# A change to a kernel

A Trainium2 kernel in raw Bass. Each change is traced through the code before it is run; then its result is given, and at the end why.

## The inputs

From the reference program:

~~~python
D_MODEL = 1024
BATCH = 1
SEQ = 1024
DEPTH = 2
N_EVEN = (DEPTH + 1) // 2
N_ODD = DEPTH // 2
HEAD_DIM = 64
ATTN_HEADS = D_MODEL // (2 * HEAD_DIM)
ATTN_KV_HEADS = max(1, ATTN_HEADS // 4)
WINDOW = 128
ATTN_BLOCK = 128
SSM_D_INNER = D_MODEL // 2
SSM_HEAD_DIM = 64
SSM_HEADS = SSM_D_INNER // SSM_HEAD_DIM
SSM_GROUPS = 2
SSM_D_STATE = 128
SSM_CONV = 4
SSM_CHUNK = 128
SSM_CONV_CH = SSM_D_INNER + 2 * SSM_GROUPS * SSM_D_STATE
Q_COLS = ATTN_HEADS * HEAD_DIM
KV_COLS = ATTN_KV_HEADS * HEAD_DIM
MIX_WIDTH = Q_COLS + SSM_D_INNER
IN_COLS = Q_COLS + 2 * KV_COLS + SSM_D_INNER + SSM_CONV_CH + SSM_HEADS
CONV_CH = D_MODEL
CONV_KERNEL = 31
MOE_GROUPS = 4
MOE_EXPERTS_PER_GROUP = 8
MOE_EXPERTS = MOE_GROUPS * MOE_EXPERTS_PER_GROUP
MOE_TOP_K = 2
EXPERT_FF = D_MODEL // 2
MOE_BLOCK = 128
RMS_EPS = 1e-6
LN_EPS = 1e-5
kernel_name = 'hybrid_swa_ssd_conformer_hmoe'
~~~

The reference program's inputs, by name, type and shape:

~~~text
x: float32 [1, 1024, 1024]
mix_norm_g: float32 [1, 1024]
w_in: float32 [1, 1024, 2312]
q_norm_g: float32 [1, 64]
k_norm_g: float32 [1, 64]
attn_sinks: float32 [1, 8]
ssm_conv_w: float32 [1, 4, 1024]
ssm_conv_b: float32 [1, 1024]
ssm_dt_bias: float32 [1, 8]
ssm_a_log: float32 [1, 8]
ssm_d: float32 [1, 8]
ssm_out_norm_g: float32 [1, 512]
w_out: float32 [1, 1024, 1024]
conv_norm_g: float32 [1, 1024]
conv_w_pw1: float32 [1, 1024, 2048]
conv_b_pw1: float32 [1, 2048]
conv_w_dw: float32 [1, 31, 1024]
conv_b_dw: float32 [1, 1024]
conv_ln_g: float32 [1, 1024]
conv_ln_b: float32 [1, 1024]
conv_w_pw2: float32 [1, 1024, 1024]
conv_b_pw2: float32 [1, 1024]
moe_norm_g: float32 [2, 1024]
moe_w_group: float32 [2, 1024, 4]
moe_b_group: float32 [2, 4]
moe_w_expert: float32 [2, 1024, 32]
moe_b_expert: float32 [2, 4, 8]
moe_w_gate_up: float32 [2, 32, 1024, 1024]
moe_w_down: float32 [2, 32, 512, 1024]
~~~

## The kernel

This version passes the check below. Parts that the changes do not touch are left out, as marked.

~~~python
from contextlib import ExitStack
import math
import numpy as np
import concourse.bass as bass
import concourse.mybir as mybir
from concourse.alu_op_type import AluOpType as ALU
F32 = mybir.dt.float32
I32 = mybir.dt.int32
BF16 = mybir.dt.bfloat16
ACT = mybir.ActivationFunctionType
AX = mybir.AxisListType
P = 128
D = 1024
T = 1024
NT = T // P
KD = D // P
# ... lines 17 to 29 left out
NE = NG * EG
# ... lines 31 to 37 left out
TB = 32
FIXED, FULL, LARGE = 2, 2, 14
# ... lines 40 to 42 left out
def capacities():
    n = NE - FIXED
    by_place = [3 * TB] * FIXED + [0] * n
    for nth in range(n):
        by_place[FIXED + place_of(nth)] = TB * (2 + (nth < FULL + LARGE) + (nth < FULL))
    return by_place
CAP = capacities()
class Link:
    def __init__(self, eng, sem, per=None):
        self.eng, self.sem, self.per, self.base, self.n = eng, sem, per, 0, 0
    def begin(self, turn):
        if self.per is not None and self.n:
            assert self.n == self.per, (self.n, self.per)
        self.base, self.n = turn * self.per, 0
    def __call__(self, ins):
        self.n += 1
        ins.then_inc(self.sem, 1)
        self.eng.wait_ge(self.sem, self.base + self.n)
# ... lines 61 to 82 left out
class Trunk:
    def __init__(self, nc, ins, out):
        self.nc, self.i, self.out = nc, ins, out
    def build(self):
        nc = self.nc
        with ExitStack() as ctx:
# ... lines 89 to 95 left out
            self.ps = ctx.enter_context(nc.psum_tensor("ps", [P, 8, 512], F32))
# ... lines 97 to 99 left out
            self.hbuf = nc.dram_tensor("h_rows", (T, D), F32).ap()
            self.ybuf = nc.dram_tensor("y_rows", (2 * T, D), F32).ap()
            self.dma_sems = [{n: ctx.enter_context(nc.semaphore(f"{n}_{layer}")) for n in (
                "table_made", "gathered0", "gathered1", "stored0", "stored1", "stored2", "stored3",
                "over_gathered", "over_stored")} for layer in range(2)]
# ... lines 105 to 115 left out
    I = k.i
# ... lines 117 to 123 left out
def mixer(k):
    nc, x, ident, upper, ones, mhalf, ps = k.nc, k.x, k.ident, k.upper, k.ones, k.mhalf, k.ps
    I = k.i
    G_IN, CONV_B, CONV_W, G_SSM, G_QK, ROWS = 0, 1, 2, 6, 7, 8
    with ExitStack() as ctx:
        sb = lambda name, shape, dt=F32: ctx.enter_context(nc.sbuf_tensor(name, shape, dt))
        sem = semaphores(nc, ctx)
# ... lines 131 to 208 left out
        dve_link, act_link, pool_link = sem("dve_link"), sem("act_link"), sem("pool_link")
# ... lines 210 to 236 left out
        def _(pool):
# ... lines 238 to 243 left out
            pool.affine_select(out=ident[:], in_=ident[:], compare_op=ALU.not_equal, fill=1.0, base=0,
                               pattern=[[-1, P]], channel_multiplier=1).then_inc(ident_ready, 1)
            pool.affine_select(out=upper[:], in_=upper[:], compare_op=ALU.is_ge, fill=0.0, base=0,
# ... lines 247 to 257 left out
            aff = dict(fill=NEG, base=0, pattern=[[-1, P]], channel_multiplier=1)
# ... lines 259 to 261 left out
            seen = dict(fill=NEG, base=0, pattern=[[1, P]], channel_multiplier=-1)
            pool.affine_select(out=mask[:, 1, 0:P], in_=mask[:, 1, 0:P], compare_op=ALU.is_gt, **seen).then_inc(consts, 1)
# ... lines 264 to 281 left out
            def dt_and_rows(c, p):
# ... lines 283 to 285 left out
                pool.tensor_tensor(ua[:], upper[:, :].unsqueeze(1).to_broadcast([P, NS, P]),
                                   a[:, :].unsqueeze(2).to_broadcast([P, NS, P]), ALU.mult).then_inc(ua_ready, 1)
# ... lines 288 to 293 left out
            def turn(c, p, nxt, nxt2, it):
                link.base, link.n = c * TURN_LINKS_POOL + first, 0
                pool.wait_ge(dec_ready, c + 1)
                pool.wait_ge(cb_out, c + 1)
                pool.tensor_tensor(mt[:, 0:4, :], dec[:, 0:4, :], cbm[:, 0:1, :].to_broadcast([P, 4, P]), ALU.mult).then_inc(mt_ready, 1)
                pool.tensor_tensor(mt[:, 4:8, :], dec[:, 4:8, :], cbm[:, 1:2, :].to_broadcast([P, 4, P]), ALU.mult).then_inc(mt_ready, 1)
                pool.wait_ge(xb_out, 2 * c + 2)
                pool.tensor_tensor(xde[:], xdt[:], se[:, 1, :].unsqueeze(2).to_broadcast([P, NS, DH]), ALU.mult).then_inc(xde_ready, 1)
# ... lines 302 to 321 left out
        def _(act):
# ... lines 323 to 408 left out
            def turn(c, p, nxt, nxt2, it):
                link.base, link.n = 2 * c + 2, 0
# ... lines 411 to 436 left out
        def _(dve):
            def normalise(c, p):
                dve.tensor_scalar(hn[:, :].unsqueeze(1), x[:, at(c), :], rstd[:, at(c)], None, ALU.mult).then_inc(hn_ready, 1)
            def hT_evacuate(c, p):
                dve.wait_ge(hn_turned, c + 1)
                for half in range(2):
                    dve.tensor_tensor(hT[:, 4 * half:4 * half + 4, :], ps[:, TR + half, :].rearrange("p (k t) -> p k t", k=4),
                                      par[:, 4 * half:4 * half + 4, G_IN:G_IN + 1].to_broadcast([P, 4, P]), ALU.mult).then_inc(hT_ready, 1)
            def qk_norm(c):
                dve.wait_ge(qk_squared, 2 * c + 2)
                dve.tensor_reduce(qk_ss[:, 0:NH], sq_q.rearrange("p (h d) -> p h d", d=DH), AX.X, ALU.add).then_inc(qk_summed, 1)
                dve.tensor_reduce(qk_ss[:, NH:NH + NKV], sq_k.rearrange("p (h d) -> p h d", d=DH), AX.X, ALU.add).then_inc(qk_summed, 1)
                dve.wait_ge(qk_rstd, c + 1)
                dve.tensor_tensor(qn[:].rearrange("p (h d) -> p h d", d=DH), q_raw[:].rearrange("p (h d) -> p h d", d=DH),
                                  qk_r[:, 0:8].unsqueeze(2).to_broadcast([P, NH, DH]), ALU.mult).then_inc(qk_normed, 1)
                for g in range(NKV):
                    ins = dve.tensor_scalar(kd[:, g, :, :], kvd[:, g * DH:(g + 1) * DH].unsqueeze(1).to_broadcast([P, 2, DH]),
# ... lines 454 to 471 left out
            link = Link(dve, dve_link)
# ... lines 473 to 475 left out
            turned = ps[:, S4, 0:KD * ROWS].rearrange("p (k n) -> p k n", k=KD)
            dve.tensor_copy(par[:, :, 0:G_QK], turned[:, :, 0:G_QK]).then_inc(par_ready, 1)
            dve.tensor_copy(par[:, 0:2, G_QK:ROWS], turned[:, 0:2, G_QK:ROWS]).then_inc(par_ready, 1)
# ... lines 479 to 489 left out
            def scores(c, p, g):
                dve.wait_ge(scored, 2 * c + g + 1)
                for b in range(2):
                    dve.tensor_tensor(s[:, g, 2 * b:2 * b + 2, :], ps[:, S4 + b, :].rearrange("p (j q) -> p j q", j=2),
                                      mask[:, p:p + 1, :].to_broadcast([P, 2, 2 * P]), ALU.add).then_inc(s_masked, 1)
                dve.wait_ge(s_masked, 4 * c + 2 * g + 2)
                dve.tensor_reduce(m[:, g, :], s[:, g, :, :], AX.X, ALU.max).then_inc(s_out, 1)
# ... lines 497 to 502 left out
            def yT_evacuate(c):
# ... lines 504 to 507 left out
                dve.tensor_tensor(yT[:, 4:8, :], ps[:, TR + 1, :].rearrange("p (k t) -> p k t", k=4),
                                  par[:, 4:8, G_SSM:G_SSM + 1].to_broadcast([P, 4, P]), ALU.mult).then_inc(yT_ready, 1)
# ... lines 510 to 514 left out
            def turn(c, p, nxt, nxt2, it):
                link.base, link.n = c * TURN + BEFORE, 0
# ... lines 517 to 527 left out
                dve.tensor_tensor(cbm[:], ps[:, B6, 0:256].rearrange("p (g l) -> p g l", g=2),
                                  upper[:, :].unsqueeze(1).to_broadcast([P, 2, P]), ALU.mult).then_inc(cb_out, 1)
# ... lines 530 to 532 left out
                link(dve.tensor_tensor(xskip[:].rearrange("p (h d) -> p h d", d=DH), xs, d_skip[:].unsqueeze(2).to_broadcast([P, NS, DH]), ALU.mult))
                dve.tensor_tensor(xdt[:], xs, dt[:, p, :].unsqueeze(2).to_broadcast([P, NS, DH]), ALU.mult).then_inc(xb_out, 1)
# ... lines 535 to 538 left out
                for g, bank in ((0, B7), (1, B6)):
                    rows = ps[:, bank, :].rearrange("p (h l) -> p h l", h=4)
                    dve.tensor_copy(sm[:, 2, 4 * g:4 * g + 4].unsqueeze(2), rows[:, :, P - 1:P]).then_inc(dve_link, 1)
# ... lines 542 to 545 left out
                dve.wait_ge(dve_link, link.base + link.n)
# ... lines 547 to 557 left out
                for g in range(2):
                    heads = lambda ap: ap.rearrange("p (j b d) -> p b j d", b=2, d=DH)
                    dve.tensor_tensor(heads(ycat[:, 256 * g:256 * g + 256]), heads(ps[:, S4, 256 * g:256 * g + 256]),
                                      rden[:, g, :].rearrange("p (b j) -> p b j", b=2).unsqueeze(3).to_broadcast([P, 2, 2, DH]),
                                      ALU.mult).then_inc(pv_out, 1)
                dve.wait_ge(y_done, c + 1)
                bc = lambda ap: ap.unsqueeze(2).to_broadcast([P, NS, DH])
# ... lines 565 to 739 left out
def moe(k, layer):
    nc, x, ident, upper, ones, mhalf, ps, I = k.nc, k.x, k.ident, k.upper, k.ones, k.mhalf, k.ps, k.i
    PAD = 1 << 16
    w_router, b_router, g_moe, gates = k.w_router[layer], k.b_router[layer], k.g_moe[layer], k.gates
    g_exp = k.g_exp[layer]
    blocks_of = [(q, tl) for q in range(NE) for tl in range(CAP[q] // TB)]
    first_of = [next(n for n, b in enumerate(blocks_of) if b[0] == q) for q in range(NE)]
    last_of = [first_of[q] + CAP[q] // TB - 1 for q in range(NE)]
    NB = len(blocks_of)
    NSORT = NE - FIXED
    with ExitStack() as ctx:
        sb = lambda name, shape, dt=F32: ctx.enter_context(nc.sbuf_tensor(f"{name}{layer}", shape, dt))
        sem = semaphores(nc, ctx, str(layer))
# ... lines 753 to 756 left out
        def early(shape):
            n = math.prod(shape[1:])
            b = 0 if used[0] + n <= KD * 2 * FF else 1
            flat = third[b][:, used[b]:used[b] + n]
            used[b] += n
            assert used[1] <= KF * D
            if len(shape) == 2:
                return flat
            names = "abc"[:len(shape) - 1]
            return flat.rearrange(f"p ({' '.join(names)}) -> p {' '.join(names)}", **dict(zip(names, shape[1:])))
# ... lines 767 to 769 left out
        hidx = sb("hidx", [P, NE], I32)
        yidx = sb("yidx", [P, P // TB, NE], I32)
        ss, rstd = sb("m_ss", [P, NT]), sb("m_rstd", [P, NT])
        h = early([P, 4, D])
        xT = sb("xT", [P, 2, KD, P])
        L = early([P, NT, NR])
        strict = early([P, P])
        desc = sb("desc", [P, NE])
        eid = sb("eid", [P, NE])
        pos_row = early([P, P])
# ... lines 780 to 783 left out
        slot_ids = sb("slot_ids", [P, 2, NT], I32)
        slot_next = sb("slot_next", [P, 2 * NT])
        pad = sb("pad", [P, MAX_OVER], I32)
        scan_mask = early([P, NE, NT + 1])
        gm, gw, wm = sb("gm", [P, NT]), sb("gw", [P, NT]), sb("wm", [P, NT])
        ge, go = sb("ge", [P, NT, NG]), sb("go", [P, NT, NG])
        E, W = early([P, NT, NE]), early([P, NT, NE])
        M = early([P, 2, NT, NE])
        M_flat = M[:, :, :, :].rearrange("p j i e -> p (j i) e")
        Msel = early([P, 2, NT, NE])
        Msel_flat = Msel[:, :, :, :].rearrange("p j i e -> p (j i) e")
        both = early([P, NE, NT + 1])
        top = [sb("top1_", [P, NT]), sb("top2_", [P, NT])]
        ex, den = sb("ex", [P, NT]), sb("m_den", [P, NT])
        pre = early([P, NE, NT + 1])
        rank = early([P, NE, NT])
        rank_sel, place_sel = early([P, 2 * NT]), early([P, 2 * NT])
        key = early([P, NE])
        cmp = early([P, NE, NE])
        nth = early([P, NSORT])
        up_to = early([P, NSORT])
        place = early([P, NE])
        V = early([P, 2 * NT, NE])
        R = early([P, 2 * NT, P])
# ... lines 808 to 813 stand in the diff
        cap_e, excess = early([P, NE]), early([P, NE])
        extra, incl, shift, oe = sb("extra", [P, NE]), sb("incl", [P, NE]), sb("shift", [P, NE]), sb("oe", [P, MAX_OVER])
        one_row = sb("one_row", [P, NE])
        pos, posf = sb("pos", [P, 2 * NT], I32), sb("posf", [P, 2 * NT])
        xg = sb("xg", [P, 2, D])
        sg = sb("sg", [P, 2, P])
        hh = sb("hh", [P, 2, P])
        hhT = sb("hhT", [P, 2, P])
        y = sb("my", [P, 4, D // 4])
        over_y = R[:, 0:NT, :].rearrange("p n t -> p (n t)")
        over_hh = R[:, NT:NT + KF, :]
        over_sg = R[:, NT + KF:2 * NT, :].rearrange("p n t -> p (n t)")
        over_slot = sb("over_slot", [P, 1], I32)
        over_h = sb("over_h", [P, 1])
        over_ih = sb("over_ih", [P, 1], I32)
        squared, rstd_ready, h_ready, x_turned, x_copied = sem("m_squared"), sem("m_rstd_ready"), sem("m_h_ready"), sem("m_turned"), sem("m_copied")
        h_stored = [sem(f"h_stored{n}_") for n in range(4)]
        scaled, routed, consts = sem("m_scaled"), sem("m_routed"), sem("m_consts")
# ... lines 832 to 837 stand in the diff
        wd_loaded = [sem(f"wd_loaded{p}_") for p in range(3)]
        zeroed = sem("zeroed")
        gathered = [k.dma_sems[layer][f"gathered{n}"] for n in range(2)]
        stored = [k.dma_sems[layer][f"stored{n}"] for n in range(4)]
        turned, xT_ready, gu_done, silu_ready, hh_ready = sem("e_turned"), sem("xT_ready"), sem("gu_done"), sem("silu_ready"), sem("hh_ready")
        hhT_ready, d_done, y_ready = sem("hhT_ready"), sem("d_done"), sem("e_y_ready")
        o_gathered, o_stored = k.dma_sems[layer]["over_gathered"], k.dma_sems[layer]["over_stored"]
        o_idx, o_index, o_turned, o_xT, o_gu, o_silu, o_hh, o_d, o_y, o_w = (sem(n) for n in (
            "o_idx", "o_index", "o_turned", "o_xT", "o_gu", "o_silu", "o_hh", "o_d", "o_y", "o_w"))
        waited, sp_waited = sem("e_waited"), sem("sp_waited")
        if layer == 1:
            y_loaded = [sem(f"y_loaded{i}_") for i in range(NT)]
            x_sum, out_done = sem("x_sum"), sem("out_done")
        w_gu = I["moe_w_gate_up"][layer].rearrange("e (p k) n -> e p k n", p=P)
        w_down = I["moe_w_down"][layer].rearrange("e (p k) n -> e p k n", p=P)
        y_quarters = k.ybuf.rearrange("t (g n) -> (t g) n", g=4)
        LOGITS, TABLE, RANKS, TOTALS, SPREAD = 4, 5, 6, 7, 0
        TRN, GU, Y = 0, 2, 6
        GATE, UP, DOWN = 2, 3, 4
        def load_gate_up(sp, e, p):
            sp.dma_start(wgu[:, p, :, :], w_gu[at(e)].rearrange("a p k n -> p (a k) n")).then_inc(gu_loaded[p], 16)
        def load_down(sp, e, p):
            sp.dma_start(wd[:, p, :, :], w_down[at(e)].rearrange("a p k n -> p (a k) n")).then_inc(wd_loaded[p], 16)
        def turns_over(eng, turn):
            n = eng.value_load(n_over[0:1, 0:1], min_val=0, max_val=MAX_OVER)
            with eng.If(n > 0):
                with eng.Fori(0, n) as j:
                    turn(j)
# ... lines 866 to 878 stand in the diff
                if q == 2:
                    sp.wait_ge(over_ready, 1)
                    for n in range(4):
                        sp.wait_ge(h_stored[n], 16 * NT // 4)
                else:
                    sp.wait_ge(gu_done, last_of[q - 3] + 1)
                load_gate_up(sp, e, q % 3)
# ... lines 886 to 891 stand in the diff
                sp.wait_ge(stored[n], 16 * len(range(n, NB, 4)))
            sp.wait_ge(table_made, 16 * 2 * NT)
            sp.wait_ge(over_ready, 1)
            def over(j):
                sp.dma_start(over_slot[:], k.token_slot[bass.ds(j * P, P), :]).then_inc(o_idx, 16)
                e = sp.value_load(over_expert[0:1, at(j)], min_val=0, max_val=NE - 1)
                sp.dma_start(wgu[:, 0, :, :], w_gu[at(e)].rearrange("a p k n -> p (a k) n")).then_inc(o_w, 16)
                sp.dma_start(wd[:, 0, :, :], w_down[at(e)].rearrange("a p k n -> p (a k) n")).then_inc(o_w, 16)
                sp.wait_ge(o_stored, j * 16 + 16)
                sp.sem_inc(sp_waited, 1)
            turns_over(sp, over)
            if layer == 1:
                for i in range(NT):
                    for j in range(2):
                        sp.dma_start(wgu[:, j, i, :], k.ybuf[j * T + i * P:j * T + (i + 1) * P, :]).then_inc(y_loaded[i], 16)
                for i in range(NT):
                    sp.wait_ge(x_sum, 2 * i + 2)
                    sp.dma_start(k.out[0, i * P:(i + 1) * P, :], x[:, i, :]).then_inc(out_done, 16)
                sp.wait_ge(out_done, 16 * NT)
        @block.scalar
        def _(act):
            junk = y[:, :, :].rearrange("p a n -> p (a n)")
            for i in range(NT):
# ... lines 915 to 918 left out
            for i in range(NT):
                if i >= 4:
                    act.wait_ge(h_stored[i % 4], 16 * (i // 4))
                act.activation(h[:, i % 4, :].rearrange("q (k p) -> q k p", k=KD), x[:, i, :].rearrange("q (p k) -> q k p", k=KD),
                               ACT.Copy, scale=rstd[:, i:i + 1]).then_inc(h_ready, 1)
                act.wait_ge(h_ready, i + 1)
# ... lines 925 to 951 left out
        def _(pool):
            link = Link(pool, pool_link)
            pool.memset(pad[:], PAD).then_inc(consts, 1)
            pool.memset(xg[:], 0.0).then_inc(zeroed, 1)
            pool.wait_ge(k.router_loaded, 16 * 6 * (layer + 1))
            pool.tensor_tensor(w_router[:, :, :], w_router[:, :, :], g_moe[:, :].unsqueeze(2).to_broadcast([P, KD, NR]), ALU.mult).then_inc(scaled, 1)
# ... lines 958 to 965 left out
            link(pool.affine_select(out=strict[:], in_=strict[:], compare_op=ALU.is_gt, fill=0.0, base=0,
                                    pattern=[[1, P]], channel_multiplier=-1))
            link(pool.iota(iota_i[:], [[1, P]], base=0, channel_multiplier=0))
            link(pool.iota(slot_ids[:], [[T, 2], [P, NT]], base=0, channel_multiplier=1))
            link(pool.tensor_copy(eid[:], iota_i[:, 0:NE]))
            link(pool.tensor_copy(place[:, 0:FIXED], iota_i[:, 0:FIXED]))
            link(pool.iota(iota_i[:], [[TB // 2, 2], [TB, P // TB], [1, TB // 2]], base=0, channel_multiplier=0))
            link(pool.tensor_copy(pos_row[:], iota_i[:]))
            link(pool.tensor_copy(slot_next[:], slot_ids[:].rearrange("p j i -> p (j i)")))
            link(pool.tensor_scalar(slot_next[:], slot_next[:], 1.0, None, ALU.add))
            link(pool.tensor_tensor(fold[:], ident[:, 0:NE], ident[:, NE:2 * NE], ALU.add))
            for g in range(2, P // NE):
                link(pool.tensor_tensor(fold[:], fold[:], ident[:, NE * g:NE * g + NE], ALU.add))
            link(pool.memset(quarter_f[:], 0.0))
            for g in range(1, 4):
                link(pool.affine_select(out=quarter_f[:, g:g + 1], in_=ones[:, 0:1], compare_op=ALU.is_ge, fill=0.0, base=-TB * g,
                                        pattern=[[0, 1]], channel_multiplier=1))
            link(pool.tensor_tensor(quarter[:], quarter_f[:, 1:2], quarter_f[:, 2:3], ALU.add))
            link(pool.tensor_tensor(quarter[:], quarter[:], quarter_f[:, 3:4], ALU.add))
            link(pool.tensor_scalar(quarter[:], quarter[:], 4.0, None, ALU.subtract))
            pool.tensor_scalar(desc[:], eid[:], -1.0, float(NE), ALU.mult, ALU.add).then_inc(consts, 1)
            last_h, last_y, last_slot = pool.to_reg(T - 1), pool.to_reg(8 * T - 1), pool.to_reg(MAX_OVER * P - 1)
            last_row = pool.to_reg(2 * T - 1)
            def gather(q):
                pool.indirect_dma_start(out=xg[:, q % 2, :], out_offset=None, in_=k.hbuf,
                                        in_offset=bass.IndirectOffsetOnAxis(ap=hidx[:, q:q + 1], axis=0),
                                        bounds_check=last_h, oob_is_err=False).then_inc(gathered[q % 2], 16)
            def scatter(n):
                q, tl = blocks_of[n]
                pool.wait_ge(y_ready, n + 1)
                pool.indirect_dma_start(out=y_quarters, out_offset=bass.IndirectOffsetOnAxis(ap=yidx[:, tl, q:q + 1], axis=0),
                                        in_=y[:, n % 4, :], in_offset=None, bounds_check=last_y,
                                        oob_is_err=False).then_inc(stored[n % 4], 16)
            def over_slots(n):
                pool.indirect_dma_start(out=k.token_slot, out_offset=bass.IndirectOffsetOnAxis(ap=pos[:, n:n + 1], axis=0),
                                        in_=slot_ids[:, n // NT, n % NT:n % NT + 1], in_offset=None, bounds_check=last_slot,
                                        oob_is_err=False).then_inc(table_made, 16)
            pool.wait_ge(zeroed, 1)
# ... lines 1004 to 1019 stand in the diff
                        pool.wait_ge(over_ready, 1)
                    over_slots(q - 4)
            def over(j):
                pool.wait_ge(o_index, j * 2 + 2)
                pool.sem_inc(waited, 1)
                pool.indirect_dma_start(out=xg[:, 0, :], out_offset=None, in_=k.hbuf,
                                        in_offset=bass.IndirectOffsetOnAxis(ap=over_ih[:, 0:1], axis=0),
                                        bounds_check=last_h, oob_is_err=False).then_inc(o_gathered, 16)
                pool.wait_ge(o_y, j * 2 + 2)
                pool.sem_inc(waited, 1)
                pool.indirect_dma_start(out=k.ybuf, out_offset=bass.IndirectOffsetOnAxis(ap=over_slot[:, 0:1], axis=0),
                                        in_=over_y, in_offset=None, bounds_check=last_row,
                                        oob_is_err=False).then_inc(o_stored, 16)
            turns_over(pool, over)
        @block.tensor
        def _(pe):
            def turn_x(i):
                if i >= 2:
                    pe.wait_ge(x_copied, 2 * i - 2)
                for j in range(KD):
                    mm = pe.transpose(ps[:, 2 * (i % 2) + j // 4, (j % 4) * P:(j % 4 + 1) * P], x[:, i, j * P:(j + 1) * P], ident[:])
                mm.then_inc(x_turned, 1)
            def route(i):
                pe.wait_ge(x_copied, 2 * i + 2)
                for j in range(KD):
                    mm = pe.matmul(ps[:, LOGITS, i * NR:(i + 1) * NR], xT[:, i % 2, j, :], w_router[:, j, :], start=(j == 0), stop=(j == KD - 1))
                mm.then_inc(routed, 1)
            for i in range(NT):
                turn_x(i)
                if i == 1:
                    pe.wait_ge(scaled, 1)
                if i:
                    route(i - 1)
            route(NT - 1)
            pe.wait_ge(both_ready, 1)
            pe.wait_ge(consts, 2)
            pe.matmul(ps[:, TOTALS, 0:NE * (NT + 1)], ones[:], both[:].rearrange("p e i -> p (e i)"), start=True, stop=True).then_inc(ranked, 1)
            pe.matmul(ps[:, RANKS, 0:NE * NT].rearrange("p (e i) -> p e i", i=NT), strict[:], both[:, :, 1:NT + 1], start=True, stop=True).then_inc(ranked, 1)
            for n in range(2 * NT):
                if n % NT == 0:
                    pe.wait_ge(rows_ready, n // NT + 1)
                g = n % 4
# ... lines 1062 to 1071 stand in the diff
                    columns = ps[:, TRN + j // 4, (j % 4) * P:(j % 4 + 1) * P]
                    if by_rank:
                        columns = columns.rearrange("p (b h t) -> p h b t", h=2, t=TB // 2)
                    mm = pe.transpose(columns, xg[:, buf, j * P:(j + 1) * P], ident[:])
                mm.then_inc(done, 1)
            def turn_expert(q):
                pe.wait_ge(gathered[q % 2], 16 * (q // 2 + 1))
                if q:
                    pe.wait_ge(xT_ready, 2 * q)
                turn_tokens(q % 2, turned)
            def gate_up(n):
                q, tl = blocks_of[n]
                if tl == 0:
                    pe.wait_ge(xT_ready, 2 * q + 2)
                    pe.wait_ge(gu_loaded[q % 3], 16 * (q // 3 + 1))
                if n >= 2:
                    pe.wait_ge(hh_ready, n - 1)
                for j in range(KD):
                    for g in range(4):
                        mm = pe.matmul(ps[TB * g:TB * g + TB, GU + n % 2, 0:2 * P].rearrange("p (a f) -> p a f", a=2),
                                       xT[:, q % 2, j, TB * tl:TB * tl + TB],
                                       wgu[:, q % 3, j, :].rearrange("p (a f) -> p a f", a=2)[:, :, P * g:P * g + P],
                                       start=(j == 0), stop=(j == KD - 1))
                mm.then_inc(gu_done, 1)
            def down(n):
                q, tl = blocks_of[n]
                pe.wait_ge(hhT_ready, n + 1)
                if tl == 0:
                    pe.wait_ge(wd_loaded[q % 3], 16 * (q // 3 + 1))
                if n >= 2:
                    pe.wait_ge(y_ready, n - 1)
                for j in range(KF):
                    for g in range(4):
# ... lines 1105 to 1111 stand in the diff
                gate_up(n)
                if n >= 1:
                    down(n - 1)
                if tl == 0 and q + 1 < NE:
                    turn_expert(q + 1)
            down(NB - 1)
            def over(j):
                pe.wait_ge(o_gathered, j * 16 + 16)
                turn_tokens(0, o_turned, by_rank=False)
                pe.wait_ge(o_xT, j * 2 + 2)
                pe.wait_ge(o_w, j * 32 + 32)
                for f in range(2 * KF):
                    for i in range(KD):
                        mm = pe.matmul(ps[:, GATE + f // KF, (f % KF) * P:(f % KF + 1) * P],
                                       wgu[:, 0, i, :].rearrange("p (a f k) -> p a k f", a=2, k=KF)[:, f // KF, f % KF, :], xT[:, 0, i, :],
                                       start=(i == 0), stop=(i == KD - 1))
                mm.then_inc(o_gu, 1)
                pe.wait_ge(o_hh, j + 1)
                for half in range(2):
                    for i in range(KF):
                        mm = pe.matmul(ps[:, DOWN + half, :], over_hh[:, i, :], wd[:, 0, i, 512 * half:512 * half + 512],
                                       start=(i == 0), stop=(i == KF - 1))
                mm.then_inc(o_d, 1)
# ... lines 1135 to 1137 left out
        def _(dve):
            link = Link(dve, dve_link)
            tt, ts, stt = dve.tensor_tensor, dve.tensor_scalar, dve.scalar_tensor_tensor
# ... lines 1141 to 1144 left out
            by_group = lambda ap: ap.unsqueeze(2).to_broadcast([P, NT, NG])
            by_expert = lambda ap: ap.unsqueeze(2).to_broadcast([P, NT, NE])
            in_tiles = lambda ap, n: ap.unsqueeze(1).to_broadcast([P, NT, n])
            by_slot = lambda ap, n: ap.unsqueeze(2).to_broadcast([P, 2 * NT, n])
            in_slots = lambda ap, n: ap.unsqueeze(1).to_broadcast([P, 2 * NT, n])
# ... lines 1150 to 1152 left out
            link(tt(L[:], ps[:, LOGITS, 0:NT * NR].rearrange("p (i n) -> p i n", i=NT), rstd[:, :].unsqueeze(2).to_broadcast([P, NT, NR]), ALU.mult))
            link(tt(L[:], L[:], in_tiles(b_router[:], NR), ALU.add))
            G = L[:, :, 0:NG]
            link(dve.tensor_reduce(gm[:], G, AX.X, ALU.max))
            tt(ge[:], G, by_group(gm[:]), ALU.subtract).then_inc(ge_in, 1)
            link(tt(go[:], G, by_group(gm[:]), ALU.is_equal))
            link(tt(go[:], go[:], in_tiles(desc[:, 0:NG], NG), ALU.mult))
            link(dve.tensor_reduce(wm[:], go[:], AX.X, ALU.max))
            link(tt(go[:], go[:], by_group(wm[:]), ALU.is_equal))
            link(ts(go[:], go[:], 1.0, -NEG, ALU.subtract, ALU.mult))
            link(tt(E[:].rearrange("p i (g e) -> p i g e", g=NG), L[:, :, NG:NR].rearrange("p i (g e) -> p i g e", g=NG),
                    go[:].unsqueeze(3).to_broadcast([P, NT, NG, EG]), ALU.add))
            for j in range(2):
                link(dve.tensor_reduce(top[j][:], E[:], AX.X, ALU.max))
                link(tt(W[:], E[:], by_expert(top[j][:]), ALU.is_equal))
                link(tt(W[:], W[:], in_tiles(desc[:], NE), ALU.mult))
                link(dve.tensor_reduce(wm[:], W[:], AX.X, ALU.max))
                link(tt(M[:, j, :, :], W[:], by_expert(wm[:]), ALU.is_equal))
                if j == 0:
                    link(stt(out=E[:], in0=M[:, 0, :, :], scalar=2 * NEG, in1=E[:], op0=ALU.mult, op1=ALU.add))
            tt(both[:, :, 1:NT + 1].rearrange("p e i -> p i e"), M[:, 0, :, :], M[:, 1, :, :], ALU.add).then_inc(both_ready, 1)
            tt(ex[:], top[1][:], top[0][:], ALU.subtract).then_inc(ex_in, 1)
            dve.wait_ge(ranked, 1)
            link(dve.tensor_tensor_scan(pre[:].rearrange("p e i -> p (e i)"), scan_mask[:].rearrange("p e i -> p (e i)"),
                                        ps[:, TOTALS, 0:NE * (NT + 1)], 0.0, ALU.mult, ALU.add))
            counts = pre[:, :, NT]
# ... lines 1179 to 1220 stand in the diff
            ts(yidx[:], yf[:], quarter[:, 0:1], None, ALU.add).then_inc(y_index, 1)
            def xT_evacuate(p, tokens, out):
                for half in range(2):
                    tt(xT[:, p, 4 * half:4 * half + 4, 0:tokens], ps[:, TRN + half, :].rearrange("p (k t) -> p k t", k=4)[:, :, 0:tokens],
                       g_exp[:, 4 * half:4 * half + 4].unsqueeze(2).to_broadcast([P, 4, tokens]), ALU.mult).then_inc(out, 1)
            by_k = lambda ap: ap.rearrange("q (f k) -> q k f", k=KF)
            def hidden(n):
                dve.wait_ge(silu_ready, n + 1)
                tt(hh[:, n % 2, :].rearrange("q (k f) -> q k f", k=KF), by_k(sg[:, n % 2, :]), by_k(ps[:, GU + n % 2, P:2 * P]), ALU.mult).then_inc(hh_ready, 1)
                dve.wait_ge(hh_ready, n + 1)
                if n >= 2:
                    dve.wait_ge(d_done, n - 1)
                dve.transpose(hhT[:, n % 2, :], hh[:, n % 2, :]).then_inc(hhT_ready, 1)
            def sort_weights():
                link(tt(cmp[:], eid[:, :].unsqueeze(2).to_broadcast([P, NE, NE]), place[:, :].unsqueeze(1).to_broadcast([P, NE, NE]), ALU.is_equal))
                link(tt(cmp[:], cmp[:], eid[:, :].unsqueeze(1).to_broadcast([P, NE, NE]), ALU.mult))
                link(dve.tensor_reduce(order_f[:], cmp[:], AX.X, ALU.add))
                dve.tensor_copy(order[:], order_f[:]).then_inc(order_ready, 1)
            def weigh_choices():
                dve.wait_ge(ex_out, 1)
                dve.wait_ge(ge_out, 1)
                link(dve.tensor_reduce(gw[:], ge[:], AX.X, ALU.add))
                link(dve.reciprocal(gw[:], gw[:]))
                link(ts(den[:], ex[:], 1.0, None, ALU.add))
                link(dve.reciprocal(den[:], den[:]))
                link(tt(gates[:, 0, :], gw[:], den[:], ALU.mult))
                link(tt(gates[:, 1, :], gates[:, 0, :], ex[:], ALU.mult))
            def count_overflow():
                cap = cap_e[:, FIXED:NE]
                dve.memset(cap_e[:, 0:FIXED], float(CAP[0])).then_inc(dve_link, 1)
                link.n += 1
                link(ts(cap, nth[:], float(FULL + LARGE), float(TB), ALU.is_lt, ALU.mult))
                link(ts(up_to[:], nth[:], float(FULL), float(TB), ALU.is_lt, ALU.mult))
                link(tt(cap, cap, up_to[:], ALU.add))
                link(ts(cap, cap, float(2 * TB), None, ALU.add))
                link(tt(excess[:], counts, cap_e[:], ALU.subtract))
                link(ts(extra[:], excess[:], 0.0, None, ALU.is_gt))
                for j in range(1, T // P):
                    link(stt(out=extra[:], in0=excess[:], scalar=float(j * P), in1=extra[:], op0=ALU.is_gt, op1=ALU.add))
            def place_overflow():
                link(dve.tensor_tensor_scan(incl[:], one_row[:], extra[:], 0.0, ALU.mult, ALU.add))
                link(dve.tensor_copy(n_over[:], incl[:, NE - 1:NE]))
                link(tt(cmp[:], incl[:].unsqueeze(1).to_broadcast([P, MAX_OVER, NE]), eid[:].unsqueeze(2).to_broadcast([P, MAX_OVER, NE]), ALU.is_le))
                link(dve.tensor_reduce(oe[:], cmp[:], AX.X, ALU.add))
                link(ts(oe[:], oe[:], float(NE - 1), None, ALU.min))
                link(dve.tensor_copy(over_expert[:], oe[:]))
                link(tt(shift[:], incl[:], extra[:], ALU.subtract))
                link(stt(out=shift[:], in0=shift[:], scalar=float(P), in1=cap_e[:], op0=ALU.mult, op1=ALU.subtract))
            def index_overflow():
                link(tt(E[:], rank[:].rearrange("p e i -> p i e"), in_tiles(cap_e[:], NE), ALU.is_lt))
                link(tt(W[:], rank[:].rearrange("p e i -> p i e"), in_tiles(shift[:], NE), ALU.add))
                link(stt(out=W[:], in0=E[:], scalar=float(PAD), in1=W[:], op0=ALU.mult, op1=ALU.add))
                for j in range(2):
                    link(tt(Msel[:, j, :, :], M[:, j, :, :], W[:], ALU.mult))
                link(dve.tensor_reduce(posf[:], Msel_flat, AX.X, ALU.add))
# ... lines 1276 to 1278 left out
            dve.wait_ge(turned, 1)
            xT_evacuate(0, CAP[0], xT_ready)
            count_overflow()
            for n in range(NB):
                q, tl = blocks_of[n]
                hidden(n)
                if tl == 0 and q + 1 < NE:
                    dve.wait_ge(turned, q + 2)
# ... lines 1287 to 1293 left out
            def over(j):
                dve.wait_ge(o_idx, j * 16 + 16)
                ts(over_h[:], over_slot[:], float(T), float(-T), ALU.is_ge, ALU.mult).then_inc(o_index, 1)
                dve.wait_ge(o_index, j * 2 + 1)
                tt(over_ih[:], over_slot[:], over_h[:], ALU.add).then_inc(o_index, 1)
# ... lines 1299 to 1301 left out
                tt(over_hh[:, :, :].rearrange("p k t -> p (k t)"), over_sg, ps[:, UP, :], ALU.mult).then_inc(o_hh, 1)
            turns_over(dve, over)
            for i in range(NT if layer == 1 else 0):
                dve.wait_ge(y_loaded[i], 32)
                for j in range(2):
                    stt(out=x[:, i, :], in0=wgu[:, j, i, :], scalar=gates[:, j, i:i + 1], in1=x[:, i, :],
# ... lines 1308 to 1311 left out
def load_conformer_rows(k, sp):
    I = k.i
    for at0, name, n in ((0, "conv_w_dw", TAPS), (C_GAIN, "conv_norm_g", 1), (C_BA, "conv_b_pw1", 2),
                         (C_BDW, "conv_b_dw", 1), (C_LNG, "conv_ln_g", 1), (C_LNB, "conv_ln_b", 1)):
        src = I[name][0] if n == TAPS else I[name].rearrange("a (n d) -> (a n) d", d=D)
        for half in range(2):
            sp.dma_start(k.c_rows[C_ROWS * half + at0:C_ROWS * half + at0 + n, :], src[:, D // 2 * half:D // 2 * half + D // 2]).then_inc(k.rows_loaded, 16)
def conformer(k):
    nc, x, ident, mhalf, ps, I = k.nc, k.x, k.ident, k.mhalf, k.ps, k.i
    PE_TAPS = (6, 2)
    CT = D // P
    HALF = T // 2
# ... lines 1324 to 1328 left out
    with ExitStack() as ctx:
        sb = lambda name, shape, dt=F32: ctx.enter_context(nc.sbuf_tensor(name, shape, dt))
        sem = semaphores(nc, ctx)
        w_pw2 = sb("w_pw2", [P, KD, D])
        conv = sb("conv", [P, CT, T])
        hT = sb("c_hT", [P, KD, T])
        u = sb("u", [P, CT, HALO + T])
# ... lines 1336 to 1350 left out
        turned, hT_low, hT_high, pool_link = sem("c_turned"), sem("hT_low"), sem("hT_high"), sem("c_pool_link")
# ... lines 1352 to 1371 left out
        def _(sp):
            for i in range(NT):
                sp.dma_start(y0[:, i, :], k.ybuf[i * P:(i + 1) * P, :]).then_inc(y_loaded[i], 16)
                sp.dma_start(y1[:, i, :], k.ybuf[T + i * P:T + (i + 1) * P, :]).then_inc(y_loaded[i], 16)
# ... lines 1376 to 1386 left out
        def _(pe):
            def turn_x(i):
# ... lines 1389 to 1395 left out
                mm.then_inc(turned, 1)
# ... lines 1397 to 1485 left out
        def _(act):
# ... lines 1487 to 1497 left out
            def spread(i):
                act.wait_ge(rstd_ready, i + 1)
                if i >= 2:
                    act.wait_ge(turned, i - 1)
                act.activation(scale[:, i % 2, :], ident[:], ACT.Copy, scale=rstd[:, i:i + 1]).then_inc(scale_ready, 1)
            def hT_evacuate(i):
                act.wait_ge(turned, i + 1)
# ... lines 1505 to 1535 left out
            for i in range(NT):
                square(i)
                if i >= 1:
                    spread(i - 1)
# ... lines 1540 to 1543 left out
            spread(NT - 1)
# ... lines 1545 to 1560 left out
        def _(pool):
# ... lines 1562 to 1567 left out
            pool.wait_ge(turned, NT)
# ... lines 1569 to 1577 left out
        def _(dve):
# ... lines 1579 to 1585 left out
            def hT_evacuate(i):
                dve.wait_ge(turned, i + 1)
                dve.tensor_tensor(hT[:, 0:4, i * P:(i + 1) * P], ps[:, TURN1 + 2 * (i % 2), :].rearrange("p (k t) -> p k t", k=4),
                                  par[:, 0:4, C_GAIN:C_GAIN + 1].to_broadcast([P, 4, P]), ALU.mult).then_inc(hT_low, 1)
# ... lines 1590 to 1659 left out
def kernel(**inputs):
# ... lines 1661 to 1668 left out
    out = nc.dram_tensor("out", (1, T, D), F32, kind="ExternalOutput").ap()
# ... lines 1670 to 1672 left out
~~~

## The check

Each version is built for the chip and then run in the instruction-level simulator with its race detector on. The run must end, and the outputs must be finite and agree with the reference within bounds. A version can fail by a data race, a semaphore race, a deadlock, NaN or inf, wrong values, a read of memory that it has not written, or a refusal by the build. The simulator fills memory that was never written with NaN and refuses most reads of bytes that still belong to an earlier tile.

## Change 1, to the kernel above

~~~diff
--- before.py
+++ after.py
@@ -808,6 +808,7 @@
         tabT = early([P, P])
         tabT_rows = early([P, P // TB, P])
         fold = sb("fold", [P, NE])
+        fold_sorted, place_col = early([P, NE]), early([P, 1])
         empty, wrap, hf = early([P, NE]), early([P, NE]), early([P, NE])
         empty_y, yf = early([P, P // TB, NE]), early([P, P // TB, NE])
         order_f = early([P, NE])
@@ -832,6 +833,7 @@
         ge_in, ge_out, ex_in, ex_out = sem("ge_in"), sem("ge_out"), sem("ex_in"), sem("ex_out")
         both_ready, ranked, rows_ready, tabled = sem("both_ready"), sem("ranked"), sem("rows_ready"), sem("tabled")
         tab_ready, spread, h_index, y_index, order_ready = sem("tab_ready"), sem("spread"), sem("h_index"), sem("y_index"), sem("order_ready")
+        fold_ready = sem("fold_ready")
         over_ready, padded, table_made = sem("over_ready"), sem("padded"), k.dma_sems[layer]["table_made"]
         dve_link, pool_link = sem("m_dve_link"), sem("m_pool_link")
         gu_loaded = [sem(f"gu_loaded{p}_") for p in range(3)]
@@ -866,13 +868,13 @@
         block = ctx.enter_context(nc.Block())
         @block.sync
         def _(sp):
-            for p in range(FIXED):
-                load_gate_up(sp, p, p)
-                load_down(sp, p, p)
+            load_gate_up(sp, 0, 0)
+            load_down(sp, 0, 0)
             sp.wait_ge(consts, 1)
             sp.dma_start(k.token_slot.rearrange("(p n) a -> p (n a)", p=P), pad[:]).then_inc(padded, 16)
-            if layer == 0:
-                load_conformer_rows(k, sp)
+            sp.wait_ge(h_ready, NT)
+            load_gate_up(sp, 1, 1)
+            load_down(sp, 1, 1)
             sp.wait_ge(order_ready, 1)
             for q in range(FIXED, NE):
                 e = sp.value_load(order[0:1, q:q + 1], min_val=0, max_val=NE - 1)
@@ -886,6 +888,8 @@
                 if q > 2:
                     sp.wait_ge(d_done, last_of[q - 3] + 1)
                 load_down(sp, e, q % 3)
+            if layer == 0:
+                load_conformer_rows(k, sp)
             sp.wait_ge(gu_done, NB)
             sp.wait_ge(d_done, NB)
             for n in range(4):
@@ -1004,16 +1008,20 @@
             for n in range(4):
                 pool.wait_ge(h_stored[n], 16 * NT // 4)
             pool.wait_ge(h_index, 1)
-            for q in range(2):
+            for q in range(FIXED):
                 gather(q)
+            pool.wait_ge(h_index, 2)
+            pool.wait_ge(turned, 1)
+            pool.wait_ge(gathered[0], 16)
+            gather(2)
             pool.wait_ge(y_index, 1)
             for q in range(NE):
-                if q + 2 < NE:
-                    pool.wait_ge(turned, q + 1)
-                    pool.wait_ge(gathered[q % 2], 16 * (q // 2 + 1))
-                    gather(q + 2)
                 for n in range(first_of[q], last_of[q] + 1):
                     scatter(n)
+                    if n == first_of[q] and q + 3 < NE:
+                        pool.wait_ge(turned, q + 2)
+                        pool.wait_ge(gathered[(q + 1) % 2], 16 * ((q + 1) // 2 + 1))
+                        gather(q + 3)
                 if 4 <= q < 4 + 2 * NT:
                     if q == 4:
                         pool.wait_ge(padded, 16)
@@ -1062,10 +1070,12 @@
                 mm = pe.matmul(ps[NE * g:NE * g + NE, TABLE, 0:P], V[:, n, :], R[:, n, :], start=(n < 4), stop=(n >= 2 * NT - 4))
             mm.then_inc(tabled, 1)
             pe.wait_ge(tab_ready, 1)
-            pe.matmul(ps[:, SPREAD, 0:NE], tabT[:], fold[:], start=True, stop=True).then_inc(spread, 1)
+            pe.matmul(ps[:, SPREAD, 0:FIXED], tabT[:], fold[:, 0:FIXED], start=True, stop=True).then_inc(spread, 1)
             pe.wait_ge(tab_ready, 3)
+            pe.wait_ge(fold_ready, 1)
+            pe.matmul(ps[:, TOTALS, 0:NE], tabT[:], fold_sorted[:], start=True, stop=True).then_inc(spread, 1)
             for b in range(P // TB):
-                mm = pe.matmul(ps[:, RANKS, b * NE:(b + 1) * NE], tabT_rows[:, b, :], fold[:], start=True, stop=True)
+                mm = pe.matmul(ps[:, RANKS, b * NE:(b + 1) * NE], tabT_rows[:, b, :], fold_sorted[:], start=True, stop=True)
             mm.then_inc(spread, 1)
             def turn_tokens(buf, done, by_rank=True):
                 for j in range(KD):
@@ -1105,7 +1115,6 @@
                         mm = pe.matmul(ps[TB * g:TB * g + TB, Y + n % 2, 0:D // 4], hhT[:, n % 2, TB * j:TB * j + TB],
                                        wd[:, q % 3, j, D // 4 * g:D // 4 * g + D // 4], start=(j == 0), stop=(j == KF - 1))
                 mm.then_inc(d_done, 1)
-            pe.wait_ge(h_index, 1)
             turn_expert(0)
             for n in range(NB):
                 q, tl = blocks_of[n]
@@ -1179,42 +1188,43 @@
             dve.wait_ge(ranked, 2)
             tt(rank[:], ps[:, RANKS, 0:NE * NT].rearrange("p (e i) -> p e i", i=NT), pre[:, :, 0:NT], ALU.add).then_inc(dve_link, 1)
             link.n += 1
+            link(tt(V[:, 0:NT, :], M[:, 0, :, :], rank[:].rearrange("p e i -> p i e"), ALU.mult))
+            link(tt(V[:, NT:2 * NT, :], M[:, 1, :, :], rank[:].rearrange("p e i -> p i e"), ALU.mult))
+            link(dve.tensor_reduce(rank_sel[:], V[:], AX.X, ALU.add))
+            link(tt(V[:], M_flat, by_slot(slot_next[:], NE), ALU.mult))
+            for j in range(2):
+                tt(R[:, NT * j:NT * j + NT, :], pos_row[:, :].unsqueeze(1).to_broadcast([P, NT, P]),
+                   rank_sel[:, NT * j:NT * j + NT].unsqueeze(2).to_broadcast([P, NT, P]), ALU.is_equal).then_inc(rows_ready, 1)
             link(stt(out=key[:], in0=counts, scalar=float(NE), in1=desc[:], op0=ALU.mult, op1=ALU.add))
             late = key[:, FIXED:NE]
             link(tt(cmp[:, 0:NSORT, 0:NSORT], late.unsqueeze(1).to_broadcast([P, NSORT, NSORT]), late.unsqueeze(2).to_broadcast([P, NSORT, NSORT]), ALU.is_gt))
+            dve.wait_ge(tabled, 1)
+            dve.tensor_copy(tabT[:], ps[:, TABLE, 0:P]).then_inc(tab_ready, 1)
             link(dve.tensor_reduce(nth[:], cmp[:, 0:NSORT, 0:NSORT], AX.X, ALU.add))
+            def row_index(tab, q0, q1):
+                ts(empty[:, q0:q1], tab, 0.0, float(PAD), ALU.is_equal, ALU.mult).then_inc(dve_link, 1)
+                link.n += 1
+                link(ts(wrap[:, q0:q1], tab, float(T), float(-T), ALU.is_gt, ALU.mult))
+                link(stt(out=hf[:, q0:q1], in0=tab, scalar=-1.0, in1=empty[:, q0:q1], op0=ALU.add, op1=ALU.add))
+                tt(hidx[:, q0:q1], hf[:, q0:q1], wrap[:, q0:q1], ALU.add).then_inc(h_index, 1)
+            dve.wait_ge(spread, 1)
+            row_index(ps[:, SPREAD, 0:FIXED], 0, FIXED)
+            for half in range(2):
+                dve.tensor_copy(tabT_rows[:].rearrange("p b (g h t) -> p h b g t", h=2, t=TB // 2)[:, half, :, :, :],
+                                ps[:, TABLE, half * P // 2:(half + 1) * P // 2].rearrange("p (b t) -> p b t", t=TB // 2).unsqueeze(2)
+                                .to_broadcast([P, P // TB, 4, TB // 2])).then_inc(tab_ready, 1)
             late_place = place[:, FIXED:NE]
             link(ts(up_to[:], nth[:], 2.0, None, ALU.mult))
             link(stt(out=late_place, in0=nth[:], scalar=float(TURNS), in1=up_to[:], op0=ALU.add, op1=ALU.min))
             link(ts(up_to[:], nth[:], float(LAST_FULL), None, ALU.is_ge))
             link(stt(out=up_to[:], in0=nth[:], scalar=float(1 - 2 * LAST_FULL - TURNS), in1=up_to[:], op0=ALU.add, op1=ALU.mult))
             link(stt(out=late_place, in0=late_place, scalar=float(FIXED), in1=up_to[:], op0=ALU.add, op1=ALU.add))
-            tt(Msel_flat, M_flat, in_slots(place[:], NE), ALU.mult).then_inc(dve_link, 1)
-            link.n += 1
-            link(tt(V[:, 0:NT, :], M[:, 0, :, :], rank[:].rearrange("p e i -> p i e"), ALU.mult))
-            link(tt(V[:, NT:2 * NT, :], M[:, 1, :, :], rank[:].rearrange("p e i -> p i e"), ALU.mult))
-            dve.tensor_reduce(rank_sel[:], V[:], AX.X, ALU.add).then_inc(dve_link, 1)
-            link.n += 1
-            link(dve.tensor_reduce(place_sel[:], Msel_flat, AX.X, ALU.add))
-            link(tt(V[:], in_slots(eid[:], NE), by_slot(place_sel[:], NE), ALU.is_equal))
-            link(tt(V[:], V[:], by_slot(slot_next[:], NE), ALU.mult))
-            for j in range(2):
-                tt(R[:, NT * j:NT * j + NT, :], pos_row[:, :].unsqueeze(1).to_broadcast([P, NT, P]),
-                   rank_sel[:, NT * j:NT * j + NT].unsqueeze(2).to_broadcast([P, NT, P]), ALU.is_equal).then_inc(rows_ready, 1)
-            dve.wait_ge(tabled, 1)
-            dve.tensor_copy(tabT[:], ps[:, TABLE, 0:P]).then_inc(tab_ready, 1)
-            for half in range(2):
-                dve.tensor_copy(tabT_rows[:].rearrange("p b (g h t) -> p h b g t", h=2, t=TB // 2)[:, half, :, :, :],
-                                ps[:, TABLE, half * P // 2:(half + 1) * P // 2].rearrange("p (b t) -> p b t", t=TB // 2).unsqueeze(2)
-                                .to_broadcast([P, P // TB, 4, TB // 2])).then_inc(tab_ready, 1)
-            dve.wait_ge(spread, 1)
-            tab = ps[:, SPREAD, 0:NE]
-            ts(empty[:], tab, 0.0, float(PAD), ALU.is_equal, ALU.mult).then_inc(dve_link, 1)
-            link.n += 1
-            link(ts(wrap[:], tab, float(T), float(-T), ALU.is_gt, ALU.mult))
-            link(stt(out=hf[:], in0=tab, scalar=-1.0, in1=empty[:], op0=ALU.add, op1=ALU.add))
-            tt(hidx[:], hf[:], wrap[:], ALU.add).then_inc(h_index, 1)
+            link(tt(fold_sorted[:], fold[:], place[:], ALU.mult))
+            link(dve.tensor_reduce(place_col[:], fold_sorted[:], AX.X, ALU.add))
+            ts(fold_sorted[:], eid[:], place_col[:, 0:1], None, ALU.is_equal).then_inc(fold_ready, 1)
             dve.wait_ge(spread, 2)
+            row_index(ps[:, TOTALS, FIXED:NE], FIXED, NE)
+            dve.wait_ge(spread, 3)
             rows = ps[:, RANKS, 0:P // TB * NE].rearrange("p (b e) -> p b e", e=NE)
             link(ts(empty_y[:], rows, 0.0, float(PAD), ALU.is_equal, ALU.mult))
             link(stt(out=yf[:], in0=rows, scalar=4.0, in1=empty_y[:], op0=ALU.mult, op1=ALU.add))
~~~

### Trace

1. The diff, hunk by hunk.
 - Allocation: `fold_sorted` ([P, 32]) and `place_col` ([P, 1]) from `early`.
 - Semaphore `fold_ready` is added.
 - SP: expert 1's weights now load after `h_ready` reaches NT; `load_conformer_rows` moves behind the expert loop.
 - Pool: `gather(2)` goes before `y_index`; the loop issues `gather(q + 3)` after the first scatter of q.
 - PE: the SPREAD matmul shrinks to 2 columns. A new matmul into TOTALS uses `fold_sorted`, as do the RANKS matmuls. The `h_index` wait before `turn_expert(0)` goes.
 - DVE: V, `rank_sel` and R move ahead of `key`; `row_index` runs twice; `fold_sorted` is built; `Msel` and `place_sel` work is removed.

2. Space: does `early` still fit? The third buffers hold 8192 and 4096 floats. Walking the printed calls: h 4096, L 288, strict and pos_row 256, scan_mask 288, E and W 512, M 512, Msel 512, both 288, pre 288, rank 256, the two selectors 32, key 32 reach 7360. `cmp` (1024) goes to buffer 1. nth, up_to and place bring buffer 0 to 7452, V to 7964, R goes to buffer 1 (3072). tabT gives 8092, tabT_rows puts buffer 1 at 3584, fold_sorted and place_col give 8125, empty and wrap 8189. hf, empty_y, yf, order_f, cap_e and excess end buffer 1 at 3968, under 4096. Lines 780 to 783 may hold more `early` calls and are left out; the printed sum fits.

3. Meaning of the new table. V is now `M_flat * slot_next`, by expert id, so TABLE row 32g + e holds expert e's slots. `place_col[p]` is the sum over e of `fold[p, e] * place[p, e]`, which is place[p % 32], since `fold` has its one at e = p % 32. `fold_sorted[p, q]` is 1 where q equals that place. For experts 0 and 1 place is the identity, so `fold[:, 0:FIXED]` serves. Columns 2 to 31 come from TOTALS. The values agree with the sorted layout.

4. SP: can the later load of expert 1 stall? `h_ready` gets one increment per tile from ScalarE, 8 in all, and ScalarE's waits there are on `h_stored` and on its own `h_ready` increments, neither of which depends on SP's expert 1 load in the printed lines. No stall is visible.

5. Pool: does the gather order close a cycle? `gather(2)` waits for `turned` 1, which needs only `gather(0)`. At q = 0, `scatter(0)` waits `y_ready` 1. PE issues gate_up(0), turn_expert(1) (needs gather 1), gate_up(1), then down(0). Then gather(3) waits `turned` 2 and `gathered[1]` at 16, and buffer 3 % 2 = 1 has been turned. Middle, q = 10: gather(13) into buffer 1 waits `turned` 12, expert 11 turned out of buffer 1, and `gathered[1]` at 96, the sixth odd gather (experts 1, 3, 5, 7, 9, 11). Last trip, q = 28 issues gather(31). No cycle.

6. Does the removed `pe.wait_ge(h_index, 1)` let `turn_expert(0)` overwrite SPREAD (bank 0, also TRN) while VectorE reads it? PE waits `gathered[0]` at 16; Pool issued that gather only after `h_index` 1; that increment sits on the hidx instruction, issued after the `link` waits of wrap and hf, the last readers. The order holds transitively.

7. TOTALS and RANKS overwritten too early? PE waits `fold_ready`, incremented by a VectorE instruction behind the linked scan (TOTALS) and, through later links, behind the rank add (RANKS). Closed. `tab_ready` 3 covers tabT and both halves of tabT_rows.

8. The moved VectorE block, with its neighbours. The lines now in order are:
 `tt(rank[:], ps[:, RANKS, ...], pre[:, :, 0:NT], ALU.add).then_inc(dve_link, 1)`
 `link.n += 1`
 `link(tt(V[:, 0:NT, :], M[:, 0, :, :], rank[:]..., ALU.mult))`
 Does anything wait for rank before V reads it? `Link.__call__` receives an instruction already issued as its argument; it does `self.n += 1`, `ins.then_inc(self.sem, 1)`, and only then `self.eng.wait_ge(...)`. With the link at n = k before the rank add, the rank add raises `dve_link` to k + 1, `link.n += 1` only counts, V is issued, and the wait for k + 2 follows V. Between the write of `rank` and its read there is no wait at all; the preceding `dve.wait_ge(ranked, 2)` concerns PE.

9. Could the in-order VectorE queue close it? The Trainium skill's VectorE page says the DRAIN does not make a same-engine read after write safe and that a semaphore or an intervening op removes the stale read; a tail of the previous output was measured stale. Here V is the very next op and reads all 256 elements of `rank` per partition, the last ones included.

10. Is the uncounted form harmless elsewhere? Before the change, the instruction after the rank add was `link(stt(out=key[:], in0=counts, ..., in1=desc[:]...))`, which does not touch `rank`; its trailing wait covered both. In `row_index`, `empty` is followed by `wrap`, which reads only `tab` and writes another buffer; `hf` reads `empty` after wrap's wait. In `count_overflow`, the memset of columns 0 to 1 is followed by a write of columns 2 to 31. So each other use puts an independent instruction next; the moved V is dependent.

11. The rest of the block: the second V half, `rank_sel`, the rewrite of V, and R each follow a `link` wait on their inputs. `place_col` follows the linked `fold_sorted` product, and the in-place rewrite of `fold_sorted` follows the linked reduce. `fold` and `eid` were written by Pool before the second `consts` increment, which PE awaited before `ranked`.

12. Weighing: space, meaning, gathers and PSUM reuse close on the printed lines. Step 8 does not: `rank` is written and read by adjacent VectorE instructions with nothing ordering them, on every schedule and in both layers. The race detector should report it before values are compared. Forecast: a data race on `rank`.

Verdict before the run: it fails with a data race (chance of passing: 5 in 100).

### Result

The version failed with a data race.

~~~text
RaceCondition: Single-core race (core 0)
READ(wgu0) without proper synchronization with prior op WRITE(wgu0) which is DVE instruction #731, but this READ is only synchronized with DVE instructions through #730.
Prior Instruction I-9935 : DVE TensorTensor wait:S[ranked0]>=2 out=[dt.float32@wgu0_set+23424:[[24576, 128], [1, 256]]] in=[dt.float32@ps_set+3072:[[4096, 128], [1, 256]], dt.float32@wgu0_set+23136:[[24576, 128], [9, 32], [1, 8]]] op=AluOpType.add  update:S[m_dve_link0]++1
Current Instruction I-9936 : DVE TensorTensor out=[dt.float32@wgu0_set+23836:[[24576, 128], [1, 256]]] in=[dt.float32@wgu0_set+21824:[[24576, 128], [1, 256]], dt.float32@wgu0_set+23424:[[24576, 128], [1, 8], [8, 32]]] op=AluOpType.mult  update:S[m_dve_link0]++1
~~~

## Trying a fix

Step 8 found it. Prior #731, I-9935, is the rank add (`wgu0_set+23424`, `m_dve_link0` incremented); I-9936 is the first V product, synchronized only through #730. A repair must wait after the rank add, so `link(...)` should wrap it. The other uncounted forms precede independent instructions.

~~~diff
--- before.py
+++ after.py
@@ -1187,6 +1187,5 @@
             counts = pre[:, :, NT]
             dve.wait_ge(ranked, 2)
-            tt(rank[:], ps[:, RANKS, 0:NE * NT].rearrange("p (e i) -> p e i", i=NT), pre[:, :, 0:NT], ALU.add).then_inc(dve_link, 1)
-            link.n += 1
+            link(tt(rank[:], ps[:, RANKS, 0:NE * NT].rearrange("p (e i) -> p e i", i=NT), pre[:, :, 0:NT], ALU.add))
             link(tt(V[:, 0:NT, :], M[:, 0, :, :], rank[:].rearrange("p e i -> p i e"), ALU.mult))
             link(tt(V[:, NT:2 * NT, :], M[:, 1, :, :], rank[:].rearrange("p e i -> p i e"), ALU.mult))
~~~

`link` raises `dve_link` on the rank add and waits for that count before the first V product is issued. The total of link increments stays the same, and no space or new cross-engine wait is added. The remaining risk is a second fault that the early stop hid, in the reordered gathers, the reuse of TOTALS or the removed `h_index` wait. Each of these closes on the printed lines, so a pass is likely. Chance of passing: 87 in 100.

The patched version passed the check.

The run confirms that waiting after the rank add is enough for the simulator's check; no hunk was tested alone, and the patched version was not run on a chip. The patch cures the fault: the wait for the add now stands before the first V product. It gives up only the overlap of those two instructions and keeps the reorder. Moving `link(stt(out=key[:], ...))` back between them would also order them.

## Why change 1 failed

The rule that decides the case stands in the Trainium skill's VectorE page: the DRAIN does not make a same-engine read after write safe, and stale reads were measured on trn2. The chip is therefore exposed too; how many elements would be stale at this read order was not run.

The trace in hindsight. The forecast was right. Steps 8 and 9 decided it and hold, and step 10 named what had protected the add, the `key` instruction.

Recounted: the message places `M`, `pre`, `rank` and `V` at 5440, 6752, 7040 and 7452 elements past 16384, as step 2's sum gives. This settles its doubt about the left-out allocations for buffer 0 up to `V`; the rest of the sum recounts to 8189 and 3968. Step 5's 96 for q = 10 is right.

Step 4 rested partly on left-out ScalarE and store lines. The patched version passes with the gather order, PSUM reuse and late load unchanged, so those doubts close in the simulator. Step 12's "in both layers" follows from the code; the message shows layer 0.

To carry over. When a reorder changes which instruction follows a VectorE write that only increments and counts (`link.n += 1`), check whether the new neighbour reads that output, because `Link` waits only after the instruction it wraps.
